# A change to a kernel

A Trainium2 kernel in raw Bass. Each change is traced through the code before it is run; then its result is given, and at the end why.

## The inputs

From the reference program:

~~~python
D_MODEL = 1024
BATCH = 1
SEQ = 256
DEPTH = 2
N_META = 16
BLOCK = 128
PAD = BLOCK - N_META
MLA_HEADS = 8
MLA_NOPE = 64
MLA_ROPE = 32
MLA_QK = MLA_NOPE + MLA_ROPE
MLA_V = 64
Q_LORA = 384
KV_LORA = 256
ROPE_BASE = 10000.0
FOX_HEADS = 8
FOX_DIM = 64
CONV_WIDTH = 3
D_FF = 4 * D_MODEL
EPS = 1e-6
NEG = -1e30
N_EVEN = (DEPTH + 1) // 2
N_ODD = DEPTH // 2
ATTN_SPLITS = (Q_LORA, KV_LORA, MLA_ROPE, FOX_HEADS * FOX_DIM, FOX_HEADS * FOX_DIM, FOX_HEADS * FOX_DIM, FOX_HEADS)
ATTN_IN = Q_LORA + KV_LORA + MLA_ROPE + 3 * FOX_HEADS * FOX_DIM + FOX_HEADS
MIX_OUT = MLA_HEADS * MLA_V + FOX_HEADS * FOX_DIM
N_MIXERS = 2
N_A = (DEPTH + 1) // 2
N_B = DEPTH // 2
CHUNK = 128
A_WIDTH = 2 * D_MODEL
A_GROUPS = 8
A_GDIM = A_WIDTH // A_GROUPS
B_WIDTH = 3 * D_MODEL // 2
B_HEADS = 6
B_HDIM = B_WIDTH // B_HEADS
B_CONV = 4
LRU_C = 8.0
D_FF_2 = 3 * D_MODEL
FFN_CONV = 3
_drawn_inputs = setup_inputs
def setup_inputs(seed=0):
    out = dict(first_inputs(seed))
    for name, value in second_inputs(seed + 1).items():
        if name != "x":
            out[name + "_2"] = value
    return out
def setup_inputs(seed=0):
    import zlib
    import numpy as np
    out = dict(_drawn_inputs(seed))
    spreads = {}
    factors = {'g_mix': 3.1,
     'g_mlp': 2.843,
     'g_cq': 8.0,
     'g_ckv': 8.0,
     'g_q_mla': 8.0,
     'g_k_mla': 8.0,
     'g_q_fox': 8.0,
     'g_k_fox': 8.0,
     'b_forget': 63.408,
     'a_v_gain_2': 55.352,
     'b_conv_b_2': 200.0,
     'b_b_a_2': 200.0,
     'b_b_x_2': 200.0,
     'f_conv_b_2': 55.832,
     'norm_mix_2': 7.354,
     'norm_ffn_2': 8.0,
     'a_b_s_2': 8.0,
     'b_w_a_2': 64.0,
     'b_w_x_2': 47.528,
     'b_lambda_2': 51.944,
     'b_w_in_2': 8.0,
     'b_conv_w_2': 8.0,
     'b_w_out_2': 8.0}
    for name, (base, spread) in spreads.items():
        noise = np.random.default_rng([zlib.crc32(name.encode()), seed]).standard_normal(out[name].shape)
        drawn = base * np.exp(spread * noise) if base else spread * noise
        out[name] = __import__('jax').numpy.asarray(drawn.astype(out[name].dtype))
    for name, factor in factors.items():
        out[name] = (out[name] * factor).astype(out[name].dtype)
    return out
~~~

## The kernel

This version passes the check below. Parts that the changes do not touch are left out, as marked.

~~~python
from contextlib import ExitStack
import numpy as np
import concourse.bass as bass
from concourse import mybir
F32 = mybir.dt.float32
F32R = mybir.dt.float32r
ACT = mybir.ActivationFunctionType
ALU = mybir.AluOpType
AX = mybir.AxisListType
P = 128
D = 1024
SEQ = 256
META = 16
T0 = SEQ + META
HALO = 2
C1 = META - HALO
T1 = T0 - C1
KT = D // P
HEADS = 8
NOPE, ROPE, QK, DV = 64, 32, 96, 64
# ... lines 21 to 41 left out
B_ORDER = [("x", 0), ("x", 1), ("x", 2), ("x", 3), ("x", 4), ("x", 5), ("r", 0), ("x", 6), ("x", 7), ("r", 1),
# ... lines 43 to 71 left out
        ph = Phase(name, units, blocks, tiles, u, t)
# ... lines 73 to 85 left out
    at, out = 0, {}
# ... lines 87 to 92 left out
K_IDENT, K_MASK, K_ONES, K_COS = 0, P, 2 * P, 3 * P
K_SIN = K_COS + T0
# ... lines 95 to 99 left out
K_MASK_D = K_DIAG + HEADS
NCONST = K_MASK_D + META
NSPREAD = 4
ATANH = [1.0 / 15, 1.0 / 13, 1.0 / 11, 1.0 / 9, 1.0 / 7, 1.0 / 5, 1.0 / 3]
def program(nc, x_in, w8, w6, params_in, consts_in, rows_in, pad_in, ws_in, bs_in, out):
    ph = plan()
    pcol, npar = param_columns()
    ctx = ExitStack()
    with ctx:
# ... lines 109 to 121 left out
        consts = keep("consts", [P, NCONST])
# ... lines 123 to 129 left out
        with ExitStack() as a:
            def part(name, shape, dt=F32):
                return a.enter_context(nc.sbuf_tensor(name, shape, dt))
            chi = part("chi", [P, KT, T0], F32R)
            clo = part("clo", [P, KT, T0], F32R)
            q_mla = part("q_mla", [P, HEADS, T0])
            k_mla = part("k_mla", [P, HEADS, T0])
# ... lines 137 to 150 stand in the diff
            q_diag = part("q_diag", [P, HEADS])
            q_d = part("q_d", [P, 2])
            q_part = part("q_part", [P, 4, HEADS])
        with ExitStack() as a:
            hhi1 = a.enter_context(nc.sbuf_tensor("hhi1", [P, NH1, T1], F32R))
            hlo1 = a.enter_context(nc.sbuf_tensor("hlo1", [P, NH1, T1], F32R))
            act1 = a.enter_context(nc.sbuf_tensor("act1", [P, 2, T1], F32))
            gate_c = a.enter_context(nc.sbuf_tensor("gate_c", [P, KT, T1], F32))
# ... lines 159 to 168 left out
        kv_root, k_pe, k_scaled, k_gain = extra[:, 3, :], extra[:, 5, :], extra[:, 4, :], extra[:, 2, :]
        k_cos, k_turned, k_square, k_rot = extra[:, 0, :], extra[:, 1, :], extra[:, 6, :], extra[:, 7, :]
# ... lines 171 to 176 stand in the diff
        c_sq_at = [wide3[:, x, :] for x in range(5)]
# ... lines 178 to 188 stand in the diff
        decay = work3[:, :].rearrange("p (t n) -> p t n", t=NB)
        def h_gate(t):
# ... lines 191 to 206 left out
        ps = ctx.enter_context(nc.psum_tensor("ps", [P, 8, 512], F32))
        ident = consts[:, K_IDENT:K_IDENT + P]
        mask = consts[:, K_MASK:K_MASK + P]
# ... lines 210 to 217 left out
        consts_in_done = sem("consts_in_done")
# ... lines 219 to 239 left out
        S = {}
        def s(name):
            if name not in S:
                S[name] = sem(name)
            return S[name]
        b_tiles = [(kind, f, i) for kind, f in B_ORDER for i in range(4 if kind == "r" else 1)]
        def b_bank(kind, f, i=0):
# ... lines 247 to 258 left out
        hid0, at = {}, 0
# ... lines 260 to 330 left out
        def x_rhs(kt, c0, t, hi=xhi, lo=xlo):
            return hi[:, kt, c0:c0 + t], lo[:, kt, c0:c0 + t]
        def pe_wide(pe, p, c0, t, segs, src, made_by, norm=None, after_attention=False):
            per = UB // segs
            ring = 4 if per >= 4 else 2
            ready, base, step = made_by
            def body(it, first):
                rnd = it + p.unit0 // UB
                for j in range(UB):
                    seg, jt = j % segs, j // segs
                    bank = jt % ring + (4 - ring)
                    if seg == 0 and not (after_attention and jt < 4):
                        pe.wait_ge(tile_free, it * per + (p.tile0 + jt - ring + 1))
                    o = ps[:, bank, 0:t]
                    outs = [(o, seg == 0 and b == 0, seg == segs - 1 and b == p.blocks - 1)
                            for b in range(p.blocks)]
                    rhs = [x_rhs(seg * p.blocks + b, c0, t, *src) for b in range(p.blocks)]
                    need = None
                    if first and jt == 0:
                        def need(b, seg=seg):
                            pe.wait_ge(ready, base + step * (seg * p.blocks + b + 1))
                    unit(pe, rnd, j, outs, rhs, need, p.shift).then_inc(unit_done, 1)
                    if first and norm is not None and j == 1:
                        pe_stats(pe, norm, c0, t)
            body(0, True)
            if p.bodies > 1:
                with pe.Fori(1, p.bodies) as i:
                    body(i, False)
# ... lines 359 to 521 left out
            def high(pr, slot):
                act.wait_ge(u_done, pr + (hid0[p.name] + 1))
                nc.scalar.activation(hhi2[:, pr, :], half[:, slot, :], ACT.Copy).then_inc(uhi_done, 1)
# ... lines 525 to 544 left out
        def pool_ffn_up(pool, p, layer):
            pairs = UB // 2
            gated, whole = s(f"ffn{layer}_gelu"), s(f"ffn{layer}_taps")
            def low(pr, slot):
                pool.wait_ge(uhi_done, pr + (hid0[p.name] + 1))
                nc.gpsimd.tensor_tensor(hlo2[:, pr, :], half[:, slot, :], hhi2[:, pr, :].bitcast(F32),
                                        ALU.subtract).then_inc(ulo_done, 1)
            def body(it, last):
                for i in range(pairs):
                    pr = it * pairs + i
# ... lines 555 to 563 left out
        def dve_log_sigmoid(dve, z, e, t1, t2, res, done, exp_asked, exp_done):
# ... lines 565 to 584 left out
            for k, op in enumerate(ops):
# ... lines 586 to 590 left out
        TL_FQ, TL_PE, TL_FK, TL_FV, TL_CKV, TL_CQ, TL_KN, TL_V, TL_Q = 0, 4, 5, 9, 13, 15, 18, 22, 26
        fox_tiles = [*range(TL_FQ, TL_PE), *range(TL_FK, TL_FV)]
        N_TL = 34
# ... lines 594 to 602 stand in the diff
        mean_done, four_set, inv_set, sel_done = s("mean_eps_done"), s("four_set"), s("inv_set"), s("sel_done")
        n_ss, n_root, n_inv, n_hi, n_lo = (s("head_stat"), s("head_root"), s("head_inverse"), s("head_inverse_hi"),
                                           s("head_inverse_lo"))
        n_sq = [s(f"head_square{n}") for n in range(4)]
        n_sp, fox_out, k_out, q_out = s("head_spread"), s("fox_normed"), s("k_normed"), s("q_normed")
        q_eps_step, q_scale = s("q_eps_step"), s("q_scale")
        qd_set, qd_done, d_done, pt0_done = s("q_pad_set"), s("q_pad_done"), s("d_turned"), s("prob_0_done")
# ... lines 610 to 634 left out
        vt_ps, vt_done = s("v_turned"), s("v_tok_done")
        fox_done = s("fox_rows_done")
        sc_done, mx_done, nb_done, ex_done = s("scores_done"), s("max_done"), s("minus_max"), s("exp_done")
        rc_done, pn_done, pt_ps, pt_done = s("sum_inverse"), s("prob_done"), s("prob_turned"), s("prob_t_done")
        pv_done, ohi_done, olo_done = s("pv_done"), s("ohi_done"), s("olo_done")
# ... lines 640 to 647 stand in the diff
        D1 = items.index(("d", 1))
        KEY_SPREAD = {5: 1, 6: 2, 7: 3}
        KEY_FINAL = {4: 0, 5: 1, 6: 2, 7: 3}
        Q_PARTS = [(0, range(-1, 3)), (0, range(3, 6)), (1, range(-1, 3)), (1, range(3, 6)), (2, range(-1, 6))]
        item_of = {i: j for j, (kind, i) in enumerate(items) if kind == "h"}
        def parts(j):
            if items[j][0] == "d":
                return [(META, 0, META)]
# ... lines 656 to 661 stand in the diff
            first = pcol["conv_w"][0]
            sp.dma_start(params[:, 0:first], params_in[:, 0:first]).then_inc(small_in, 16)
            def slabs(src, first, n, cols, rnd0):
                def body(i, wait=True):
                    for k in range(RAW):
                        if wait:
                            sp.wait_ge(wlo_done, i * UB + ((rnd0 - 1) * UB + 2 * k + 2))
                        sp.dma_start(raw[:, k, 0:cols], src[first + k + i * RAW]).then_inc(raw_full[k], 16)
                if rnd0 == 0:
                    half = UB * P
                    sp.dma_start(raw[:, 0, 0:half], src[0][:, 0:half]).then_inc(s("unit0_loaded"), 16)
                    sp.wait_ge(x_loaded[1], 16)
                    sp.dma_start(raw[:, 0, half:cols], src[0][:, half:cols]).then_inc(raw_full[0], 16)
                    for i in (0, 2, 3):
                        sp.wait_ge(x_loaded[i], 16)
                    sp.dma_start(raw[:, 1, 0:half], src[1][:, 0:half]).then_inc(s("unit2_loaded"), 16)
                    sp.dma_start(raw[:, 1, half:cols], src[1][:, half:cols]).then_inc(raw_full[1], 16)
                    sp.dma_start(raw[:, 2, 0:cols], src[2]).then_inc(raw_full[2], 16)
                    sp.dma_start(consts[:, :], consts_in).then_inc(consts_in_done, 16)
                    sp.dma_start(raw[:, 3, 0:cols], src[3]).then_inc(raw_full[3], 16)
# ... lines 682 to 690 left out
            at = {8: 0, 6: 0}
# ... lines 692 to 707 left out
        def _(pe):
# ... lines 709 to 719 left out
            def whole(u):
                bank = take()
                mm = unit(pe, u // UB, u % UB, [(ps[:, bank, 0:T0], b == 0, b == 7) for b in range(8)],
                          [x_rhs(b, 0, T0) for b in range(8)])
                mm.then_inc(unit_done, 1)
                if u == 4:
                    pe.wait_ge(consts_in_done, 16)
# ... lines 727 to 740 left out
            def fox_stats(n):
                pe.wait_ge(mean_done, 1)
                head_stat(6 + n, ones[:, 0:HEADS], mean_eps, start=True)
                for i in range(4):
                    pe.wait_ge(n_sq[n], i + 1)
                    mm = head_stat(6 + n, pair_cols(i), squares[:, 4 * n + i, :], stop=i == 3)
                mm.then_inc(n_ss, 1)
            def spread(n, i, bank):
                pe.wait_ge(sel_done, 1)
                pe.wait_ge(n_lo, n + 1)
                nc.tensor.matmul(ps[:, bank, 0:T0], sel[:, i * P:(i + 1) * P], inv[:, n % 2, :], start=True,
                                 stop=True).then_inc(n_sp, 1)
            def latent_stat():
                pe.wait_ge(four_set, 1)
# ... lines 755 to 761 stand in the diff
                pe.wait_ge(n_root, 2)
                pe.wait_ge(kpe_sq, 2)
                head_stat(7, consts[64:P, K_PE:K_PE + HEADS], k_square[64:P, :], start=True)
                for i in range(4):
                    pe.wait_ge(n_sq[2], i + 1)
                    mm = head_stat(7, pair_cols(i), k_sq_at[i], stop=i == 3)
                mm.then_inc(n_ss, 1)
            def q_stats(part):
                k, xs = Q_PARTS[part]
                pe.wait_ge(q_eps_step, 6 if k == 2 else 4)
                m = META if k == 2 else P
                for x in xs:
# ... lines 774 to 786 left out
                    mm = nc.tensor.matmul(ps[0:m, 6, 2 * P + part * HEADS:2 * P + (part + 1) * HEADS], lhs, rhs,
                                          start=x == xs[0], stop=x == xs[-1])
                if k == 2:
                    mm.then_inc(n_ss, 1)
            def turn_v(w, which):
                freed, n = tile_left((TL_V if w == 0 else TL_FV) + 3)
                pe.wait_ge(freed, n)
                for kt in which:
                    a, n = KEYS[kt]
                    if w:
                        bank = take_ring()
                    else:
                        bank = 6 + kt % 2
                        pe.wait_ge(n_root, 3)
                        pe.wait_ge(vt_done, 4 if kt == 2 else 3)
                    for i in range(4):
                        mm = nc.tensor.transpose(ps[0:n, bank, i * P:(i + 1) * P], v_fm[:, w, i, a:a + n], ident)
# ... lines 804 to 838 left out
            for u in (U_KN, U_V):
                pe.wait_ge(wlo_done, u + 1)
                for i in range(4):
                    bank = take()
                    o = ps[:, bank, 0:T0]
                    for kt in range(2):
# ... lines 845 to 849 left out
                        mm = nc.tensor.matmul(o, lo, xh, start=False, stop=kt == 1)
                    if i == 3:
                        mm.then_inc(unit_done, 1)
                    else:
                        mm.then_inc(inner, 1)
                if u == U_V:
                    k_stats()
            def query_tile(x):
                if x == 0:
                    pe.wait_ge(c_lo, 5)
                if x in (2, 3):
                    pe.wait_ge(vt_done, 5 - x)
# ... lines 862 to 864 left out
                bank = tile_bank(TL_Q + x)
                o = ps[:, bank, 0:T0]
                for kt in range(3):
# ... lines 868 to 873 left out
                    xh, xl = x_rhs(kt, 0, T0, chi, clo)
# ... lines 875 to 877 left out
                    mm = nc.tensor.matmul(o, lo, xh, start=False, stop=kt == 2)
                    if b == 7:
                        mm.then_inc(unit_done, 2 if u == U_Q + 2 else 1)
                    elif kt == 2:
                        mm.then_inc(inner, 1)
# ... lines 883 to 888 stand in the diff
                    pe.wait_ge(freed, n)
                if j >= 2:
                    pe.wait_ge(ex_done, parts_done(j - 1))
                if kind == "d":
                    _, k, rows, _, _ = heads[i * HEADS]
# ... lines 894 to 897 left out
                    for hd in range(HEADS):
                        nc.tensor.matmul(o, q_pad[0:rows, META * hd:META * (hd + 1)], k[0:rows, hd, 0:META],
                                         start=hd == 0, stop=False)
                    mm = nc.tensor.matmul(o, ident[0:META, 0:META], consts[0:META, K_MASK_D:K_MASK_D + META],
                                          start=False, stop=True)
                    mm.then_inc(sc_done, 1)
                    return
                q, k, rows, _, hd = heads[i]
                if i >= HEADS:
                    pe.wait_ge(q_out, hd + 1)
                    pe.wait_ge(k_out, 2 * hd + 2)
                for r, (n, a, z) in enumerate(parts(j)):
# ... lines 910 to 925 stand in the diff
                if 1 <= j < 6:
                    q_stats(j - 1)
# ... lines 928 to 961 stand in the diff
                else:
                    pe.wait_ge(k_out, 4 * i)
# ... lines 964 to 975 left out
            for st in range(4, NIT + 3):
                if st == D1 + 2:
                    turn(D1)
                if st < NIT:
                    scores(st)
                if st in KEY_SPREAD:
                    key_spread(KEY_SPREAD[st])
                if st < NIT + 2 and st != D1 + 2:
# ... lines 984 to 990 stand in the diff
            pe_wide(pe, ph["conv_out"], 0, SEQ, 1, (hhi1, hlo1), from_hidden("conv_out"))
            pe_wide(pe, ph["mlp1_up"], META, SEQ, 1, (xhi, xlo), from_x(3), norm=3)
            pe_wide(pe, ph["mlp1_down"], 0, SEQ, 4, (hhi1, hlo1), from_hidden("mlp1_down"))
            pe_wide(pe, ph["a_v"], META, SEQ, 1, (xhi, xlo), from_x(4), norm=4)
            def av_stat():
                pe.wait_ge(s("av_ssum"), NA + 1)
                for c in range(2):
                    mm = nc.tensor.matmul(ps[:, 4, c:c + 1], ssum[:, META + c * P:META + (c + 1) * P], ones[:, 0:1],
                                          start=True, stop=True)
                mm.then_inc(s("av_stat"), 1)
            for g in range(NA // 2):
# ... lines 1002 to 1005 left out
                for i in range(4):
                    mm = nc.tensor.transpose(ps[:, 5 + g % 2, i * P:(i + 1) * P],
                                             v_a[:, 4 * f + i, c * P:(c + 1) * P], ident)
                mm.then_inc(s("av_turned"), 1)
# ... lines 1010 to 1021 left out
            for f in range(NA):
                if f >= 4:
                    pe.wait_ge(s("sv_done"), f - 3)
                for c in range(2):
                    mm = nc.tensor.matmul(ps[:, 4 + f % 4, c * P:(c + 1) * P],
# ... lines 1027 to 1095 left out
        def _(dve):
# ... lines 1097 to 1145 left out
            def k_normed(i, o):
# ... lines 1147 to 1149 left out
                bank = 7
# ... lines 1151 to 1170 left out
            def peak(j):
                kind, i = items[j]
                b, sf = j % 2, soft[:, j % 2, :, :]
# ... lines 1174 to 1176 left out
                for r, (n, a, z) in enumerate(parts(j)):
                    nc.vector.tensor_reduce(sf[0:n, 0, r:r + 1], ps[0:n, b, a:z], AX.X, ALU.max).then_inc(mx_done, 1)
# ... lines 1179 to 1181 left out
                if kind == "d" and i == 1:
                    ins = nc.vector.tensor_tensor(sf[0:META, 1, 0:1], sf[0:META, 0, 0:1], q_d[0:META, 1:2], ALU.mult)
                elif kind == "h" and i >= HEADS:
                    ins = nc.vector.tensor_tensor(sf[:, 1, :], sf[:, 0, :], q_neg[:, 0:2, i - HEADS], ALU.mult)
                else:
                    ins = nc.vector.tensor_scalar(sf[:, 1, :], sf[:, 0, :], -NOPE ** -0.5, None, ALU.mult)
                ins.then_inc(nb_done, 1)
            def normal(j):
                sf = soft[:, j % 2, :, :]
                dve.wait_ge(ex_done, parts_done(j + 1))
# ... lines 1192 to 1205 stand in the diff
                if 1 <= st <= NIT:
                    normal(st - 1)
                if st in KEY_FINAL:
                    k_normed(KEY_FINAL[st], 0)
# ... lines 1210 to 1217 stand in the diff
                    step(t - TL_Q - 4)
                if t in (7, 11):
                    inverse_lo(t // 11)
                to(min(tile_unit[t], U_Q))
                src = ps[:, tile_bank(t), 0:T0]
# ... lines 1223 to 1237 left out
                if t == TL_PE:
                    nc.vector.tensor_tensor(logit, src[0:8, :], rstd[0:8, :], ALU.mult).then_inc(s("logit"), 1)
                    nc.vector.tensor_tensor(k_pe[64:128, :], src[64:128, :], rstd[64:128, :],
                                            ALU.mult).then_inc(tile_free, 1)
                elif TL_FV <= t < TL_CKV:
                    nc.vector.tensor_tensor(v_fm[:, 1, t - TL_FV, :], src, rstd[:, :], ALU.mult).then_inc(tile_free, 1)
                elif TL_CKV <= t < TL_KN:
# ... lines 1245 to 1247 left out
                    nc.vector.scalar_tensor_tensor(out=clo[:, kt, :], in0=src, scalar=g,
                                                   in1=chi[:, kt, :].bitcast(F32), op0=ALU.mult,
                                                   op1=ALU.subtract).then_inc(c_lo, 1)
                elif TL_V <= t < TL_Q:
                    if t == TL_V:
                        dve.wait_ge(c_rstd, 1)
                    nc.vector.tensor_tensor(v_fm[:, 0, t - TL_V, :], src, kv_rstd, ALU.mult).then_inc(tile_free, 1)
# ... lines 1255 to 1459 left out
        def _(act):
# ... lines 1461 to 1492 left out
            def roots(n):
                act.wait_ge(n_ss, n + 1)
                if n == 3:
# ... lines 1496 to 1498 left out
                    nc.scalar.activation(q_inv[:, 0:2, :], q_inv[:, 0:2, :], ACT.Sqrt, scale=1.0 / QK,
                                         bias=par("eps3")).then_inc(s("q_root"), 1)
                    nc.scalar.activation(q_inv[0:META, 2, :], q_inv[0:META, 2, :], ACT.Sqrt, scale=1.0 / QK,
                                         bias=par("eps3", rows=slice(0, META))).then_inc(n_root, 1)
# ... lines 1503 to 1505 left out
                bias = par("eps2", rows=slice(0, HEADS)) if n != 2 else 0.0
                nc.scalar.activation(rms[:, n % 2, :], ps[0:HEADS, 6 + (n in (1, 2)), 0:T0], ACT.Sqrt,
                                     scale=1.0 / (NOPE, NOPE, QK)[n], bias=bias).then_inc(n_root, 1)
            def inverse_hi(n):
# ... lines 1510 to 1514 left out
                nc.scalar.activation(inv[0:HEADS, n % 2, :], rms[:, n % 2, :], ACT.Copy).then_inc(n_hi, 1)
            def turned_v(w, which):
                for kt in which:
                    n = KEYS[kt][1]
# ... lines 1519 to 1570 stand in the diff
                    turned(D1)
                if st < NIT:
                    exps(st)
                if 2 <= st < NIT + 2 and st != D1 + 2:
# ... lines 1575 to 1582 stand in the diff
                    step(t - TL_Q - 4)
                to(min(u, U_Q))
                src = ps[:, tile_bank(t), 0:T0]
# ... lines 1586 to 1593 left out
                if t == 16:
                    act.wait_ge(c_ss, 1)
                    nc.scalar.activation(kv_root, ps[:, 6, 0:T0], ACT.Sqrt, scale=1.0 / 256,
                                         bias=par("eps2")).then_inc(c_root, 1)
# ... lines 1598 to 1611 left out
                if t in fox_tiles:
                    k = fox_tiles.index(t)
                    nc.scalar.activation(squares[:, k, :], src, ACT.Square).then_inc(n_sq[k // 4], 1)
                    nc.scalar.activation(wide3[:, k, :], src, ACT.Copy).then_inc(raw_read, 1)
# ... lines 1616 to 1713 left out
            for k in range(B_STEPS):
# ... lines 1715 to 1721 left out
                if kind == "r":
                    for i in range(4):
# ... lines 1724 to 1728 left out
                        if i < 2:
                            nc.scalar.activation(work1[:, t, :], src, ACT.Sigmoid,
                                                 bias=par("b_b_a", t)).then_inc(gate_free, 1)
                        else:
                            if t >= 2:
                                act.wait_ge(s("b_ix"), t - 1)
                            nc.scalar.activation(act2[:, t % 2, :], src, ACT.Sigmoid,
                                                 bias=par("b_b_x", t)).then_inc(gate_free, 1)
                if k >= 2 and k - 2 < len(B_ORDER) and B_ORDER[k - 2][0] == "x":
                    t = B_ORDER[k - 2][1]
                    act.wait_ge(u_done, hid0["b_x"] + t + 1)
                    nc.scalar.activation(hhi2[:, t, :], xb[:, t, :], ACT.Copy).then_inc(uhi_done, 1)
                for t in B_DECAY.get(k, ()):
# ... lines 1742 to 1744 left out
                    nc.scalar.activation(decay[:, t, :], work1[:, t, :], ACT.Exp, scale=L).then_inc(s("b_exp"), 1)
# ... lines 1746 to 1751 left out
                for t, n in B_GELU.get(k, ()):
                    act.wait_ge(tile_free, p.tile0 + sum(x[0] != "r" for x in B_ORDER[:B_AT["g", t + n - 1] + 1]))
                    nc.scalar.activation(h_gates(t, n), h_gates(t, n), ACT.Gelu_apprx_tanh).then_inc(s("b_gelu"), n)
                if k in B_HIGH:
                    t = B_HIGH[k]
                    act.wait_ge(u_done, hid0["b_in"] + t + 2)
                    nc.scalar.activation(hhi2[:, t:t + 2, :], xb[:, t:t + 2, :], ACT.Copy).then_inc(uhi_done, 2)
# ... lines 1759 to 1774 left out
        @block.gpsimd
        def _(pool):
# ... lines 1777 to 1783 stand in the diff
                pool.wait_ge(ssum_done, kt + 1)
# ... lines 1785 to 1790 stand in the diff
            c, z, t2, sq_e = fg_poly, logit, f_t2, f_t1
            nc.gpsimd.tensor_tensor(sq_e, e_z, e_z, ALU.mult).then_inc(c, 1)
            pool.wait_ge(c, 1)
            nc.gpsimd.tensor_scalar(t2, sq_e, ATANH[0], None, ALU.mult).then_inc(c, 1)
            at = 2
            for a in ATANH[1:]:
                pool.wait_ge(c, at)
                nc.gpsimd.tensor_scalar(t2, t2, a, None, ALU.add).then_inc(c, 1)
                pool.wait_ge(c, at + 1)
                nc.gpsimd.tensor_tensor(t2, t2, sq_e, ALU.mult).then_inc(c, 1)
                at += 2
            pool.wait_ge(c, at)
            nc.gpsimd.tensor_scalar(t2, t2, 1.0, -2.0, ALU.add, ALU.mult).then_inc(c, 1)
            pool.wait_ge(c, at + 1)
            nc.gpsimd.tensor_tensor(t2, t2, e_z, ALU.mult).then_inc(c, 1)
            nc.gpsimd.tensor_scalar(z, z, 0.0, None, ALU.min).then_inc(c, 1)
            pool.wait_ge(c, at + 3)
# ... lines 1808 to 1814 left out
            nc.gpsimd.tensor_scalar(k_gain[ab, :], k_scaled[ab, :], par("g_k_pe", rows=ab), None,
# ... lines 1816 to 1820 left out
            pool.wait_ge(kpe_step, 3)
            nc.gpsimd.tensor_tensor(k_rot[0:32, :], k_cos[a, :], k_turned[a, :], ALU.add).then_inc(k_turn, 1)
# ... lines 1823 to 1828 stand in the diff
            nc.gpsimd.tensor_scalar(q_eps, mean_eps, 6.0, None, ALU.mult).then_inc(c, 1)
            for x in range(3):
# ... lines 1831 to 1834 left out
            pad_slots = q_pad.rearrange("p (h n) -> p h n", h=HEADS)[:, :, 0:HALO]
            def pad_queries(q, rows, g):
                nc.gpsimd.tensor_copy(pad_slots[0:rows], q[0:rows, :, C1:NQ]).then_inc(qd_done, 1)
            nc.gpsimd.memset(q_pad, 0.0).then_inc(qd_set, 1)
            pool.wait_ge(qd_set, 1)
# ... lines 1840 to 1845 stand in the diff
                q_eps_step, 1)
            pool.wait_ge(n_sq[3], 6)
            nc.gpsimd.tensor_copy(sq_d[:, 1:7], q_sq[:, :, C1:NQ].unsqueeze(2).broadcast_to([P, 6, HEADS, HALO])).then_inc(
                q_eps_step, 1)
            for i in range(HEADS):
# ... lines 1851 to 1856 left out
                r = slice(32 * (i % 4), 32 * (i % 4) + 32)
# ... lines 1858 to 1862 left out
            pool.wait_ge(qd_done, 2)
            pool.wait_ge(s("q_stats_out"), 1)
# ... lines 1865 to 1870 stand in the diff
            for j in range(UB):
                pool.wait_ge(uhi_done, hid0["conv_in"] + j + 1)
                nc.gpsimd.tensor_tensor(hlo1[:, j, 0:SEQ], act1[:, j % 2, 0:SEQ], hhi1[:, j, 0:SEQ].bitcast(F32),
                                        ALU.subtract).then_inc(ulo_done, 1)
# ... lines 1875 to 1896 left out
            def low_u(k):
                pool.wait_ge(uhi_done, k + (hid0["a_u"] + 1))
                nc.gpsimd.tensor_tensor(hlo2[:, k, :], xg[:, k % 2, 0:SEQ], hhi2[:, k, :].bitcast(F32),
                                        ALU.subtract).then_inc(ulo_done, 1)
# ... lines 1901 to 1926 left out
    kt, nt = b.shape[:2]
# ... lines 1928 to 2007 left out
    consts = z((P, NCONST), f)
# ... lines 2009 to 2013 left out
    rows = z((40, NSPREAD, P), f)
    for hd in range(HEADS):
# ... lines 2016 to 2018 left out
        for at in (hd, 32 + hd):
# ... lines 2020 to 2026 left out
    for hd in range(HEADS):
# ... lines 2028 to 2048 left out
~~~

## The check

Each version is built for the chip and then run in the instruction-level simulator with its race detector on. The run must end, and the outputs must be finite and agree with the reference within bounds. A version can fail by a data race, a semaphore race, a deadlock, NaN or inf, wrong values, a read of memory that it has not written, or a refusal by the build. The simulator fills memory that was never written with NaN and refuses most reads of bytes that still belong to an earlier tile. The race detector takes semaphore waits and drains, with what follows from them, as order. Queue order serves between TensorE's matmuls and transposes, except in the row-tile case below; on another engine it does not order a compute instruction's write after an earlier compute instruction's read, whatever the distance. It also counts as data races, when nothing orders them, two engines on one PSUM bank and 32-partition quadrant, reads included; two matmuls from different row tiles of one tiling mode into one bank and quadrant; and two Pool instructions in which different Q7 cores both read or both write the same 16 partitions, the cores being counted from each operand's start partition. A wait on an engine's compute instruction covers its earlier compute instructions. Most reads of SBUF or PSUM bytes last written under another tensor's name are refused, padding included.

## Change 1, to the kernel above

~~~diff
--- before.py
+++ after.py
@@ -137,14 +137,15 @@
             q_fox = part("q_fox", [P, HEADS, T0])
             k_fox = part("k_fox", [P, HEADS, T0])
             v_fm = part("v_fm", [P, 2, 4, T0])
-            v_tok = part("v_tok", [P, 2, 3, 4 * P])
+            v_early = part("v_early", [P, 2, HEADS // 2, P])
+            v_main = part("v_main", [P, 2, 2, HEADS // 2, 3, P // 2])
             wide = part("wide", [P, HEADS * T0])
             extra = part("extra", [P, HEADS, T0])
             rs_c = part("rs_c", [P, 2, T0])
             rms = part("rms", [HEADS, 2, T0])
             sel = part("sel", [40, NSPREAD * P], F32R)
             inv = part("inv", [40, 2, T0], F32R)
-            four = part("four", [P, P])
+            mask_r = part("mask_r", [P, 2 * P], F32R)
             soft = part("soft", [P, 2, 4, 2])
             q_inv = part("q_inv", [P, 3, HEADS])
             q_neg = part("q_neg", [P, 3, HEADS])
@@ -171,6 +172,7 @@
         logit, e_z, f_t1, f_t2, f_log = (extra[0:HEADS, x, :] for x in (0, 1, 2, 4, 5))
         mean_eps, kv_rstd = rs_c[:, 0, :], rs_c[:, 1, :]
         squares = q_mla
+        four = extra[:, 7, 0:P]
         wide3 = wide[:, :].rearrange("p (h n) -> p h n", h=HEADS)
         k_pair, q_sq, q_rope, q_swap = early[:, 0:4, :], early[:, 4:10, :], early[:, 10:12, :], early[:, 12:14, :]
         q_eps = early[:, 14, :]
@@ -178,11 +180,15 @@
         k_sq_at = [wide3[:, x, :] for x in (5, 6, 7, 0)]
         flat_x = extra[:, :, :].rearrange("p h n -> p (h n)")
         NQ = C1 + HALO
-        prob_0 = [flat_x[0:META, x * T1:(x + 1) * T1] for x in range(2)]
+        prob_0 = flat_x[:, 0:2 * T1].rearrange("p (k n) -> p k n", k=2)
+        NPR, NPT = P + META + T0, HALO + 3 * P
+        prob = wide[:, 0:4 * NPR].rearrange("p (k n) -> p k n", k=4)
+        prob_t = [wide[:, 4 * NPR:4 * NPR + NPT], flat_x[:, 4 * T0:4 * T0 + NPT]]
         prob_d = [flat_x[0:META, 2 * T0 + x * META:2 * T0 + (x + 1) * META] for x in range(2)]
+        prob_q = [flat_x[0:META, 6 * T0 + x * META:6 * T0 + (x + 1) * META] for x in range(2)]
         q_pad = flat_x[:, 3 * T0:3 * T0 + HEADS * (META + HALO)]
         q_sq_d = flat_x[:, 3 * T0 + HEADS * (META + HALO):3 * T0 + HEADS * (META + HALO) + 7 * META]
-        sel_in = v_tok[0:40, 0, 0:2, :].rearrange("p a n -> p (a n)")[:, 0:NSPREAD * P]
+        sel_in = v_early[0:40, 0, :, :].rearrange("p a n -> p (a n)")
         v_a, v_atok = work1, work2[:, :].rearrange("p (c n) -> p c n", c=2)
         ws_s = work3[:, 0:2 * GROUPS * P].rearrange("p (c n) -> p c n", c=2)
         xb = work2[:, 0:NB * SEQ].rearrange("p (t n) -> p t n", t=NB)
@@ -594,9 +600,6 @@
         Q_KIND = ["nope", "nope", "rope", "nope", "nope", "rope", "swap", "swap"]
         Q_AT = [0, 1, 0, 2, 3, 1, 0, 1]
         tile_unit = (list(range(18)) + [U_KN] * 4 + [U_V] * 4 + [U_Q + (3 * hd + 2) // 8 for hd in range(HEADS)])
-        NPR, NPT = P + META + T0, 3 * P
-        prob = [wide[:, i * NPR:(i + 1) * NPR] for i in range(3)]
-        prob_t = [wide[:, 3 * NPR + i * NPT:3 * NPR + (i + 1) * NPT] for i in range(2)]
         KEYS = [(0, META), (META, P), (META + P, P)]
         c_ss, c_root, c_rstd = s("latent_stat"), s("latent_root"), s("latent_rstd")
         c_sq, c_hi, c_lo = s("latent_square"), s("latent_hi"), s("latent_lo")
@@ -640,8 +643,8 @@
         HALF = [slice(0, 64), slice(64, 128)]
         heads = [(q_fox, k_fox, FOX_K, 1, i) for i in range(HEADS)] + [(q_mla, k_mla, QK, 0, i) for i in range(HEADS)]
         NHD = len(heads)
-        items = ([("d", 0)] + [("h", i) for i in range(HEADS)] + [("h", HEADS), ("d", 1)]
-                 + [("h", HEADS + i) for i in range(1, HEADS)])
+        items = ([("d", 0)] + [("h", i) for i in range(HEADS + 2)] + [("d", 1)]
+                 + [("h", HEADS + i) for i in range(2, HEADS)])
         NIT = len(items)
         LATE_HI = {12: U_Q + 1, 14: U_Q + 2, 16: U_Q + 3}
         LATE_LO = {14: U_Q + 1, 16: U_Q + 2, 18: U_Q + 3}
@@ -656,6 +659,13 @@
             return [(P, 0, META + P), (P, META + P, NPR)]
         def parts_done(j):
             return sum(len(parts(x)) for x in range(j))
+        def prob_of(j):
+            kind, i = items[j]
+            return prob_q[i] if kind == "d" else prob[:, i % 4, :]
+        def second(j):
+            return items[j][0] == "h" and items[j][1] % 2 == 1
+        def early_turned(j):
+            return sum(items[x][0] == "d" or second(x) for x in range(j))
         block = ctx.enter_context(nc.Block())
         @block.sync
         def _(sp):
@@ -755,7 +765,7 @@
                 pe.wait_ge(n_root, 1)
                 pe.wait_ge(c_sq, 2)
                 o = ps[:, 6, 0:T0]
-                nc.tensor.matmul(o, four[:, :], mean_eps, start=True, stop=False)
+                nc.tensor.matmul(o, four, mean_eps, start=True, stop=False)
                 nc.tensor.matmul(o, ones, c_sq_at[0], start=False, stop=False)
                 nc.tensor.matmul(o, ones, c_sq_at[1], start=False, stop=True).then_inc(c_ss, 1)
             def k_stats():
@@ -883,6 +893,8 @@
             def scores(j):
                 kind, i = items[j]
                 b = j % 2
+                if j == 1:
+                    pe.wait_ge(s("mask_rounded"), 1)
                 if j == 0:
                     pe.wait_ge(fox_done, 32)
                     freed, n = tile_left(TL_V + 2)
@@ -910,16 +922,16 @@
                     o = ps[:, b, a:z]
                     nc.tensor.matmul(o, q[0:rows, hd, NQ + r * P:NQ + (r + 1) * P], k[0:rows, hd, 0:z - a], start=True,
                                      stop=False)
-                    mm = nc.tensor.matmul(ps[:, b, z - P:z], ident, mask, start=False, stop=True)
+                    mm = nc.tensor.matmul(ps[:, b, z - P:z], mask_r[:, 0:P], mask_r[:, P:2 * P], start=False, stop=True)
                 mm.then_inc(sc_done, 1)
             def turn(j):
                 kind, i = items[j]
-                pr = prob[j % 3]
+                pr = prob_of(j)
                 pe.wait_ge(pn_done, parts_done(j + 1))
                 if j == 0:
                     pe.wait_ge(vt_done, 6)
-                else:
-                    pe.wait_ge(pt0_done, j)
+                elif kind == "d" or second(j):
+                    pe.wait_ge(pt0_done, early_turned(j))
                 if j == 1:
                     freed, n = tile_left(TL_Q + 5)
                     pe.wait_ge(freed, n)
@@ -928,34 +940,40 @@
                 if j == 6:
                     pe.wait_ge(s("q_stats_out"), 2)
                 if kind == "d":
-                    nc.tensor.transpose(ps[0:META, 6, 0:META], pr[0:META, 0:META],
-                                        ident[0:META, 0:META]).then_inc(pt_ps, 1)
+                    nc.tensor.transpose(ps[0:META, 6, 0:META], pr, ident[0:META, 0:META]).then_inc(pt_ps, 1)
                     return
                 if i >= 2:
                     pe.wait_ge(pt_done, i - 1)
                 A, B = 0, META + P
-                for x, a in enumerate((A, B)):
-                    nc.tensor.transpose(ps[0:META, 6, x * P:(x + 1) * P], pr[:, a:a + META], ident)
+                if second(j):
+                    at = i % 4 * NPR
+                    for x, a in enumerate((A, B)):
+                        nc.tensor.transpose(ps[0:3 * META, 6, x * P:(x + 1) * P],
+                                            wide[:, at + a - 2 * META:at + a + META], ident)
+                    for x, a in enumerate((A, B)):
+                        nc.tensor.transpose(ps[0:META, 6, x * P:(x + 1) * P],
+                                            wide[:, at - NPR + a:at - NPR + a + META], ident)
                 for x, a in enumerate((A + META, B + META, B + META + P)):
                     mm = nc.tensor.transpose(ps[:, 2 + i % 2, x * P:(x + 1) * P], pr[:, a:a + P], ident)
                 mm.then_inc(pt_ps, 1)
             def values(i):
                 _, _, _, w, hd = heads[i]
-                b = 4 + i % 2
-                pt, pt0 = prob_t[i % 2], prob_0[i % 2]
+                k, o2 = divmod(i, 2)
+                pt, pt0 = prob_t[i % 2], prob_0[:, k % 2, :]
                 pe.wait_ge(pt_done, i + 1)
-                if i >= 2:
-                    pe.wait_ge(olo_done, i - 1)
+                if i >= 4 and o2 == 0:
+                    pe.wait_ge(olo_done, k - 1)
                 elif i == 0:
                     pe.wait_ge(tile_free, len(dve_tiles))
-                if i == HEADS:
-                    pe.wait_ge(d_done, HEADS + 1)
-                o = ps[64 * (hd % 2):64 * (hd % 2) + DV, b, 0:T1]
-                v = slice(hd * DV, (hd + 1) * DV)
-                nc.tensor.matmul(o, v_tok[0:META, w, 0, v], pt0, start=True, stop=False)
-                nc.tensor.matmul(o[:, HALO:T1], v_tok[:, w, 1, v], pt[:, 0:2 * P], start=False, stop=False)
-                nc.tensor.matmul(o[:, HALO + P:T1], v_tok[:, w, 2, v], pt[:, 2 * P:3 * P], start=False,
-                                 stop=True).then_inc(pv_done, 1)
+                    pe.wait_ge(s("prob_0_set"), 3)
+                o = ps[:, 4 + k % 2, 0:T1]
+                v = [v_main[:, w, kt, hd // 2, o2:o2 + 2, :] for kt in range(2)]
+                nc.tensor.matmul(o, v[0], pt[:, 0:T1], start=o2 == 0, stop=False)
+                mm = nc.tensor.matmul(o[:, HALO + P:T1], v[1], pt[:, T1:T1 + P], start=False, stop=False)
+                if o2:
+                    pe.wait_ge(d_done, i + 1)
+                    mm = nc.tensor.matmul(o, v_early[:, w, hd // 2, :], pt0, start=False, stop=True)
+                mm.then_inc(pv_done, 1)
             def key_spread(i):
                 if i == 0:
                     pe.wait_ge(vt_done, 5)
@@ -984,7 +1002,7 @@
                     turn(st - 2)
                 if items[st - 3][0] == "h":
                     values(items[st - 3][1])
-            pe_wide(pe, ph["attn_out"], C1, T1, 1, (chi, clo), (olo_done, 0, 2), after_attention=True)
+            pe_wide(pe, ph["attn_out"], C1, T1, 1, (chi, clo), (olo_done, 0, 1), after_attention=True)
             pe_wide(pe, ph["mlp0_up"], C1, T1, 1, (xhi, xlo), from_x(1), norm=1)
             pe_wide(pe, ph["mlp0_down"], 0, T1, 4, (hhi1, hlo1), from_hidden("mlp0_down"))
             pe_wide(pe, ph["conv_in"], C1, T1, 1, (xhi, xlo), from_x(2), norm=2)
@@ -1192,14 +1210,19 @@
                 nc.vector.reciprocal(sf[:, 3, :], sf[:, 2, :]).then_inc(rc_done, 1)
                 dve.wait_ge(rc_done, j + 1)
                 for r, (n, a, z) in enumerate(parts(j)):
-                    pr = prob[j % 3][0:n, a:z]
+                    pr = prob_of(j)[0:n, a:z]
                     nc.vector.tensor_scalar(pr, pr, sf[0:n, 3, r:r + 1], None, ALU.mult).then_inc(pn_done, 1)
-            def low(i):
-                w, hd = heads[i][3:5]
-                rows, t = HALF[hd % 2], 4 * (1 - w) + hd // 2
-                dve.wait_ge(ohi_done, i + 1)
-                nc.vector.tensor_tensor(clo[rows, t, C1:T0], ps[rows, 4 + i % 2, 0:T1],
-                                        chi[rows, t, C1:T0].bitcast(F32), ALU.subtract).then_inc(olo_done, 1)
+            def low(k):
+                w, hd = heads[2 * k][3:5]
+                kt = 4 * (1 - w) + hd // 2
+                dve.wait_ge(ohi_done, k + 1)
+                nc.vector.tensor_tensor(clo[:, kt, C1:T0], ps[:, 4 + k % 2, 0:T1],
+                                        chi[:, kt, C1:T0].bitcast(F32), ALU.subtract).then_inc(olo_done, 1)
+            def high(k):
+                w, hd = heads[2 * k][3:5]
+                dve.wait_ge(pv_done, 2 * k + 2)
+                nc.vector.tensor_copy(chi[:, 4 * (1 - w) + hd // 2, C1:T0],
+                                      ps[:, 4 + k % 2, 0:T1]).then_inc(ohi_done, 1)
             def step(st):
                 if st < NIT:
                     peak(st)
@@ -1210,8 +1233,11 @@
                     k_normed(KEY_FINAL[st], 1)
                 if st == 8:
                     query_scale()
-                if st >= 4 and items[st - 4][0] == "h":
-                    low(items[st - 4][1])
+                if st >= 4 and second(st - 4):
+                    k = items[st - 4][1] // 2
+                    if 2 * k >= HEADS:
+                        high(k)
+                    low(k)
             dve.wait_ge(s("soft_set"), 3)
             for t in range(N_TL):
                 if t >= TL_Q + 4:
@@ -1519,52 +1545,62 @@
                     k = 3 * (1 - w) + kt
                     act.wait_ge(vt_ps, k + 1)
                     if k == 0:
-                        act.wait_ge(sel_done, 1)
+                        act.wait_ge(s("v_meta_set"), 1)
                     bank = 4 + k % 2 if w else 6 + kt % 2
-                    nc.scalar.activation(v_tok[0:n, w, kt, :], ps[0:n, bank, :], ACT.Copy).then_inc(vt_done, 1)
+                    src = ps[:, bank, :].rearrange("p (k o n) -> p k o n", k=HEADS // 2, o=2)
+                    if kt == 0:
+                        nc.scalar.activation(v_early[0:META, w, :, 0:P // 2], src[0:META, :, 0, :],
+                                             ACT.Copy).then_inc(s("v_early_done"), 1)
+                        nc.scalar.activation(v_early[2 * META:3 * META, w, :, P // 2:P], src[0:META, :, 1, :],
+                                             ACT.Copy).then_inc(vt_done, 1)
+                    else:
+                        nc.scalar.activation(v_main[:, w, kt - 1, :, 0:3:2, :], src, ACT.Copy).then_inc(vt_done, 1)
             def exps(j):
                 kind, i = items[j]
                 b, sf = j % 2, soft[:, j % 2, :, :]
                 act.wait_ge(nb_done, j + 1)
-                if j >= 3:
-                    act.wait_ge(pt_ps, j - 2)
+                if kind == "h" and i >= 4:
+                    act.wait_ge(pt_ps, item_of[i // 2 * 2 - 3] + 1)
                 for r, (n, a, z) in enumerate(parts(j)):
                     scale = NOPE ** -0.5
                     if kind == "d" and i == 1:
                         scale = q_d[0:META, 0:1]
                     if kind == "h" and i >= HEADS:
                         scale = q_inv[:, r, i - HEADS:i - HEADS + 1]
-                    nc.scalar.activation(prob[j % 3][0:n, a:z], ps[0:n, b, a:z], ACT.Exp, bias=sf[0:n, 1, r:r + 1],
+                    nc.scalar.activation(prob_of(j)[0:n, a:z], ps[0:n, b, a:z], ACT.Exp, bias=sf[0:n, 1, r:r + 1],
                                          scale=scale, accum_out=sf[0:n, 2, r:r + 1]).then_inc(ex_done, 1)
             def halo(i):
-                hd = heads[i][4]
+                hd, r = heads[i][4], slice(2 * META * (i % 2), 2 * META * (i % 2) + META)
                 d = prob_d[i // HEADS][:, HALO * hd:HALO * (hd + 1)]
-                nc.scalar.activation(prob_0[i % 2][:, 0:HALO], d, ACT.Copy).then_inc(d_done, 1)
+                nc.scalar.activation(prob_0[r, i // 2 % 2, 0:HALO], d, ACT.Copy).then_inc(d_done, 1)
             def turned(j):
                 kind, i = items[j]
                 act.wait_ge(pt_ps, j + 1)
+                if j == 0:
+                    act.wait_ge(s("prob_0_set"), 3)
                 if kind == "d":
                     nc.scalar.activation(prob_d[i], ps[0:META, 6, 0:META], ACT.Copy).then_inc(pt0_done, 1)
-                    act.wait_ge(pt0_done, j + 1)
-                    if i == 1:
-                        halo(HEADS)
+                    act.wait_ge(pt0_done, early_turned(j + 1))
                     return
                 if i >= 2:
                     act.wait_ge(pv_done, i - 1)
-                nc.scalar.activation(prob_0[i % 2][:, HALO:T1], ps[0:META, 6, 0:2 * P], ACT.Copy).then_inc(pt0_done, 1)
+                if second(j):
+                    nc.scalar.activation(prob_0[0:3 * META, i // 2 % 2, HALO:T1], ps[0:3 * META, 6, 0:2 * P],
+                                         ACT.Copy).then_inc(pt0_done, 1)
                 if j == 5:
                     nc.scalar.activation(q_part[:, :, :], ps[:, 6, 2 * P:2 * P + 4 * HEADS].rearrange(
                         "p (t h) -> p t h", t=4), ACT.Copy).then_inc(s("q_stats_out"), 1)
                     nc.scalar.activation(q_inv[0:META, 2, :], ps[0:META, 6, 2 * P + 4 * HEADS:2 * P + 5 * HEADS],
                                          ACT.Copy).then_inc(s("q_stats_out"), 1)
-                if i != HEADS:
+                if second(j) and i < HEADS:
+                    halo(i - 1)
                     halo(i)
-                nc.scalar.activation(prob_t[i % 2], ps[:, 2 + i % 2, 0:3 * P], ACT.Copy).then_inc(pt_done, 1)
-            def high(i):
-                w, hd = heads[i][3:5]
-                rows = HALF[hd % 2]
-                act.wait_ge(pv_done, i + 1)
-                nc.scalar.activation(chi[rows, 4 * (1 - w) + hd // 2, C1:T0], ps[rows, 4 + i % 2, 0:T1],
+                nc.scalar.activation(prob_t[i % 2][:, HALO:HALO + 3 * P], ps[:, 2 + i % 2, 0:3 * P],
+                                     ACT.Copy).then_inc(pt_done, 1)
+            def high(k):
+                w, hd = heads[2 * k][3:5]
+                act.wait_ge(pv_done, 2 * k + 2)
+                nc.scalar.activation(chi[:, 4 * (1 - w) + hd // 2, C1:T0], ps[:, 4 + k % 2, 0:T1],
                                      ACT.Copy).then_inc(ohi_done, 1)
             def step(st):
                 if st == D1 + 2:
@@ -1575,8 +1611,8 @@
                     turned(st - 2)
                 if st == 7:
                     roots(3)
-                if st >= 3 and items[st - 3][0] == "h":
-                    high(items[st - 3][1])
+                if st >= 3 and second(st - 3) and items[st - 3][1] < HEADS:
+                    high(items[st - 3][1] // 2)
             for t in range(N_TL):
                 u = tile_unit[t]
                 if TL_Q + 4 <= t <= TL_Q + 6:
@@ -1777,7 +1813,7 @@
             pool_clear(pool, 0)
             nc.gpsimd.memset(inv[:, :, :].bitcast(F32), 0.0).then_inc(inv_set, 1)
             pool.wait_ge(s("sqrt_ready"), 1)
-            nc.gpsimd.memset(four[:, :], 4.0).then_inc(four_set, 1)
+            nc.gpsimd.memset(four, 4.0).then_inc(four_set, 1)
             pool.wait_ge(xlo_done, KT)
             for kt in range(KT):
                 pool.wait_ge(sq_done, kt + 1)
@@ -1785,6 +1821,9 @@
                 nc.gpsimd.tensor_tensor(ssum[:, :], ssum[:, :], first_sq[kt], ALU.add).then_inc(ssum_done, 1)
             pool.wait_ge(rows_loaded, 16)
             nc.gpsimd.tensor_copy(sel[:, :], sel_in).then_inc(sel_done, 1)
+            pool.wait_ge(sel_done, 1)
+            nc.gpsimd.memset(v_early[:, :, :, :], 0.0).then_inc(s("v_meta_set"), 1)
+            nc.gpsimd.memset(v_main[:, :, :, :, 1, :], 0.0).then_inc(s("v_pad_set"), 1)
             pool.wait_ge(ssum_done, 9)
             nc.gpsimd.tensor_scalar(mean_eps, ssum[:, :], 64.0 * EPS / D, None, ALU.mult).then_inc(mean_done, 1)
             pool.wait_ge(fg_e, 1)
@@ -1823,6 +1862,11 @@
             pool.wait_ge(k_turn, 1)
             nc.gpsimd.tensor_tensor(k_rot[a, :], k_cos[a, :], k_turned[a, :], ALU.add).then_inc(k_turn, 1)
             pool.wait_ge(k_turn, 2)
+            pool.wait_ge(consts_in_done, 16)
+            nc.gpsimd.tensor_copy(mask_r[:, :], consts[:, K_IDENT:K_IDENT + 2 * P]).then_inc(s("mask_rounded"), 1)
+            pool.wait_ge(s("mask_rounded"), 1)
+            nc.gpsimd.memset(prob_0[:, :, :], 0.0).then_inc(s("prob_0_set"), 1)
+            pool.wait_ge(s("prob_0_set"), 1)
             pool.wait_ge(c_sq, 5)
             pool.wait_ge(unit_done, TL_KN)
             c = q_eps_step
@@ -1840,6 +1884,9 @@
             pool.wait_ge(fox_out, 16)
             pool.wait_ge(fox_done, 32)
             pad_queries(q_fox, FOX_K, 0)
+            pool.wait_ge(n_ss, 3)
+            for x in range(2):
+                nc.gpsimd.memset(prob_t[x][:, 0:HALO], 0.0).then_inc(s("prob_0_set"), 1)
             sq_d = q_sq_d.rearrange("p (t h n) -> p t h n", t=7, h=HEADS)
             pool.wait_ge(q_eps_step, 4)
             nc.gpsimd.tensor_copy(sq_d[:, 0], q_eps[:, C1:NQ].unsqueeze(1).broadcast_to([P, HEADS, HALO])).then_inc(
@@ -1865,6 +1912,13 @@
             for k in range(2):
                 nc.gpsimd.tensor_tensor(q_inv[:, k, :], q_part[:, 2 * k, :], q_part[:, 2 * k + 1, :],
                                         ALU.add).then_inc(s("q_stats_sum"), 1)
+            pool.wait_ge(pt0_done, early_turned(D1 + 1))
+            for i in range(HEADS, NHD):
+                hd, r = heads[i][4], slice(2 * META * (i % 2), 2 * META * (i % 2) + META)
+                if i % 2 == 0:
+                    pool.wait_ge(pv_done, i - 2)
+                nc.gpsimd.tensor_copy(prob_0[r, i // 2 % 2, 0:HALO],
+                                      prob_d[1][:, HALO * hd:HALO * (hd + 1)]).then_inc(d_done, 1)
             pool_residual(pool, ph["attn_out"], 1, 1, C1, T1)
             pool_hidden(pool, ph["mlp0_up"], hhi1, hlo1, act1, T1)
             pool_residual(pool, ph["mlp0_down"], 4, 2, C1, T1)
~~~

### Trace

1. Hunks in order.
- Allocation: `v_tok` gives way to `v_early` [P,2,4,128] and `v_main` [P,2,2,4,3,64]; `four` gives way to `mask_r` (F32R, 256 columns).
- `four` aliases `extra[:, 7, 0:P]`, the `k_rot` slot.
- `prob_0` spans 128 partitions; `prob` has 4 slots in `wide`; `prob_t[0]` lies in `wide`, `prob_t[1]` and `prob_q` in `extra`; `sel_in` moves to `v_early`.
- `items`: D1 moves from 10 to 11; helpers `prob_of`, `second`, `early_turned`.
- PE: mask matmul from `mask_r`; `turn` does the bank 6 transposes for a head pair; `values` accumulates a pair in bank 4+k%2; `attn_out` step 1.
- DVE: `low(k)` per pair, `high(k)` for k≥4.
- ACT: `turned_v`, `exps`, `halo`, `turned`, `high` rewritten.
- Pool: memsets (`v_meta_set`, `v_pad_set`, `prob_0_set`), `mask_r` copy, MLA halo copies on `d_done`.

2. Sizes. T0=272, T1=258, NPR=416, NPT=386. `wide` holds 2176; 4·416+386=2050 fits. In `flat_x`: `prob_0` 0..516, `prob_d` 544..576, `q_pad` 816..960, `q_sq_d` 960..1072, `prob_t[1]` 1088..1474 (slots 4, 5), `prob_q` 1632..1664 (slot 6), all disjoint. SBUF: `v_tok` 3072 words; new 1024+3072; `mask_r` adds 128 words net. Growth is 4608 bytes per partition; the total cannot be formed from the printed lines.

3. Is `four` still read when `k_rot` overwrites slot 7? Its reader is `latent_stat` on PE (ends with `c_ss`). The writer is Pool `tensor_tensor(k_rot[0:32, :], ...)` after `pool.wait_ge(kpe_step, 3)`. The lines raising `kpe_step` and Pool's waits at 1808 to 1820 are left out. The verdict cannot rest on this pair.

4. `v_early`: `pool.wait_ge(sel_done, 1)` puts the memset after the `sel_in` read. ACT waits `v_meta_set` at k==0 before writing rows 0:16 and 32:48. PE reads all 128 rows after `turn(0)` waits `vt_done` 6. Zeros meet zero or finite rows of `pt0`. This pair is ordered.

5. `v_pad_set` is incremented and no printed line waits on it. Is `memset(v_main[:, :, :, :, 1, :], 0.0)` ordered before PE reads it? `values(0)` waits `prob_0_set` 3, raised by later Pool instructions, and a wait on an engine's compute instruction covers its earlier compute instructions. ACT writes `0:3:2`, slots 0 and 2, other bytes. The lhsT `o2:o2+2` is [V_even,0] for o2=0 and [0,V_odd] for o2=1, so even heads land on partitions 0:64 and odd on 64:128, as `HALF` did.

6. `memset(prob_0)` covers `extra` slots 0 and 1 (`k_cos`, `k_turned`, `logit`, `e_z`). `pool.wait_ge(k_turn, 2)` precedes it, covering Pool's reads of these. `mask_r` is written under its own name after `consts_in_done`; `scores(1)` waits `mask_rounded`. `scores(0)` is of kind "d" and uses `ident`. Both operands are F32R, of the kind already used for `sel` and `inv`.

7. The `prob_t` memsets. `prob_t[0][:, 0:2]` is `wide` column 1664..1666, inside `wide3[:, 6]` (1632..1904), which is `k_sq_at[1]`, read by `k_stats`. `prob_t[1][:, 0:2]` is slot 4 (`k_scaled`, `f_t2`). `n_ss` reaches 3 at the end of `k_stats` (two `fox_stats` first), and `pool.wait_ge(n_ss, 3)` closes the PE read. Raw fox reads of `wide3` precede `fox_out` 16, also waited. `k_scaled` is read by Pool before its own `k_turn` waits. Is `prob_0_set` 3 met unambiguously? Increments are 1 (waited by Pool), then two more; waits are at 1 and 3 only, so yes.

8. `prob_q[0]` lies in slot 6, `k_square`, read by `k_stats` at rows 64:128; `prob_q` uses rows 0:16. No shared bytes. On PE, `k_stats` also precedes `scores(0)`, which `exps(0)` follows through `nb_done`.

9. `prob` slots. Head i uses slot i%4. Its previous user i-4 is last read by the turn of its pair's odd head. `exps` waits `pt_ps ≥ item_of[i//2*2-3]+1`: i=4,5 give head 1 (item 2, count 3); i=12 gives head 9 (item 10, count 11); i=14 gives head 11 (item 13, count 14). `pt_ps` order: PE issues `turn(D1)` at st=13, after turn 10 at st=12, so counts follow j. `turn(2)` is at st=4, `exps(5)` at st=5: no cycle.

10. The wide transposes. i=1: at=416; A reads `wide` 384..432, B reads 528..576. The extra 32 columns are the tail of head 0's probabilities and head 1's part A columns 112..144, both written and normalised: `pn_done ≥ parts_done(j+1)`. i=3: at=1248, reads 1216..1264, slot 2's tail, head 2. Rows 32:48 get the odd head's meta keys; the second pair of transposes overwrites rows 0:16 with the even head; rows 16:32 hold finite values against zero rows of `v_early`. All start at partition 0 with 128 input rows, so queue order serves. fp32 transposes overwrite and nothing accumulates there; `q_stats` opens its group with start and finishes it contiguously.

11. Bank 6 against ACT. `turn` waits `pt0_done ≥ early_turned(j)` for "d" or second items: j=2→1, j=4→2, j=10→5, j=11→6, j=13→7. Each is the preceding ACT read of bank 6. But `q_stats(j-1)` writes bank 6 in turns j=1..5, and for j=1,3,5 the `pt0_done` wait is gone. j=1: does `q_stats(0)` collide with ACT `turned(0)` reading `ps[0:META, 6, 0:META]`? `turn(1)` waits `pn_done ≥ parts_done(2)`=3, `freed` for TL_Q+5, and line 925 (context inside the hunk is `pe.wait_ge(freed, n)`); `q_stats` waits `q_eps_step` and lines 774 to 786, left out.

12. The ACT order decides it. ACT step st runs `exps(st)` then `turned(st-2)`. `turned(0)` runs at st=2, after `exps(2)`. `turn(1)` knows `normal(1)`, which knows `exps(1)` only. For j=3: `pn_done` covers `exps(3)` (ACT st=3), `pt_done ≥ 1` (i=2) covers `turned(1)`, st=3. `turned(2)` runs at ACT st=4 and reads `ps[0:48, 6, 0:256]`. PE earlier waits: `scores(5)` waits `ex_done ≥ parts_done(4)`, `exps(3)`; `values(0)` at st=4 waits `pt_done` 1; DVE's `peak(4)` adds `scores(4)` only. Nothing printed covers `turned(2)`. So `q_stats(2)` writes `ps[0:128, 6, 272:280]` unordered with ACT's read of bank 6, quadrants 0 and 1. The Trainium skill, PSUM — Partial Sum Buffer, states that different columns of one bank and quadrant still collide. Before the change `pe.wait_ge(pt0_done, j)` closed this for every j≥1. j=5 repeats it against `turned(4)`: `pt_done ≥ 3` covers `turned(3)` only.

13. Could the left-out waits in `q_stats` close it? They lie unchanged from a version where `pt0_done` gave the order; their content is unseen, and the printed lines give no order.

14. Remaining counts. `d_done`: ACT gives 8 by `turned(8)`, Pool 9..16 after `pt0_done` 7, which follows them on ACT. `values(9)` at PE st=13 waits `d_done` 10, after `turn(D1)` is issued: no deadlock. Pool's `pv_done ≥ i-2` frees the slot. `olo_done` counts 8 pairs, matching step 1 of `attn_out`; `ohi_done` passes from ACT (1..4) to DVE after `low(3)`.

15. Weighing. Layout, counts and arithmetic close. The open fault is the PE write by `q_stats` into bank 6 at j=1, 3, 5 against ACT's `turned` reads, unordered on every schedule since `elif kind == "d" or second(j)` drops the wait. The `four`/`k_rot` alias is a lesser unknown of the same class. The forecast is a data race on PSUM bank 6.

Verdict before the run: it fails with a data race (chance of passing: 25 in 100).

### Result

The version failed with a data race.

~~~text
PsumBankConflict: PSUM bank conflict (core 0): PE WRITE(ps) and the earlier Activation READ(ps) both use PSUM bank 6, partitions 0-31, and nothing orders them: the earlier instruction is Activation instruction #109 and engine PE is only synchronized with Activation instructions through #106.
Prior Instruction I-11887 : ACT Activation wait:S[prob_0_set]>=3 out=[dt.float32@extra_set+544:[[2176, 16], [1, 16]]] in=[dt.float32@ps_set+3072:[[4096, 16], [1, 16]], 0, 1, 0] func=ActivationFunctionType.Copy  update:S[prob_0_done]++1
Current Instruction I-1200 :  PE Matmult wait:S[q_eps_step]>=4 out=[dt.float32@ps_set+3328:[[4096, 128], [1, 8]]] in=[dt.float32@consts_set+984:[[1016, 128], [1, 8]], dt.float32@early_set+3824:[[4352, 128], [1, 128]]] start_tensor_calc=True stop_tensor_calc=False tile_size=(128, 128) tile_position=(0, 0) 
~~~

## Trying a fix

Steps 11 and 12 found it: the message is their j=1 case, `q_stats(0)` writing at 3328 (bank 6, column 256) against `turned(0)` reading at 3072. The repair must restore a `pt0_done` wait for every j≥1, including j=3 and 5, counted by `early_turned(j)`.

~~~diff
--- before.py
+++ after.py
@@ -931,5 +931,5 @@
                 if j == 0:
                     pe.wait_ge(vt_done, 6)
-                elif kind == "d" or second(j):
+                else:
                     pe.wait_ge(pt0_done, early_turned(j))
                 if j == 1:
~~~

The counts for j=1, 3 and 5 become 1, 2 and 3, reached by `turned(0)`, `turned(2)` and `turned(4)`, one ACT stage before each `turn`, so no cycle appears. `turned(0)` needs `prob_0_set` 3, whose printed Pool waits do not need `turn(1)`. Memory is unchanged. The main risk is a later fault hidden by this one, in the `d_done` copies, the pair accumulation or the values, though their printed counts close. Chance of passing: 77 in 100.

The patched version failed with a data race.

~~~text
RaceCondition: Serialization hazard (Pool instruction with Q7 core 0 writing SBUF partitions 32-47 then Pool instruction with Q7 core 2 writing SBUF partitions 32-47): the earlier instruction is Pool instruction #75 and engine Pool is only synchronized with Pool instructions through #71 when the current instruction issues; two Q7 cores both reading, or both writing, the same 16 SBUF partitions at the same time can corrupt data and hang the Pool engine (seen on trn2 hardware). Make the Pool engine wait for the earlier instruction's completion before it issues the current one.
Earlier instruction:
I-14856 :  PL TensorCopy out=[dt.float32@extra_set+69890:[[2176, 16], [1, 2]]] in=[dt.float32@extra_set+574:[[2176, 16], [1, 2]]]  update:S[d_turned]++1
Current instruction:
[cut]
~~~

### A second try, on top of the first

The PSUM fault is gone and a second one it hid shows; the first cause stands. The message is cut before the current instruction. The earlier one writes `extra` at 69890 = 32·2176 + 258, so `prob_0[32:48, 1, 0:2]`, from 574 = 560 + 2·7: the copy for i=15, Pool #75. Its operands start at partition 32 for output and 0 for input, so core 0 writes 32-47. The next full-width Pool write, likely in `pool_residual`, uses core 2 there. Pool is synchronized through #71, the copy for i=11, as `pv_done` 12 follows `d_done` 12; nothing covers #72 to #75. The change's MLA copy loop set this off. The repair must make Pool wait for its last copy: `d_done` reaches 8 from ACT plus 8 from Pool, so `NHD`. After the loop one wait covers every later Pool instruction.

~~~diff
--- before.py
+++ after.py
@@ -1920,4 +1920,5 @@
                 nc.gpsimd.tensor_copy(prob_0[r, i // 2 % 2, 0:HALO],
                                       prob_d[1][:, HALO * hd:HALO * (hd + 1)]).then_inc(d_done, 1)
+            pool.wait_ge(d_done, NHD)
             pool_residual(pool, ph["attn_out"], 1, 1, C1, T1)
             pool_hidden(pool, ph["mlp0_up"], hhi1, hlo1, act1, T1)
~~~

The count 16 needs all ACT and Pool copies, and both kinds are issued before anything that depends on later Pool work, so no cycle arises. The wait stands between #75 and the following Pool writes, whatever they wait on. Inside the loop every copy writes and reads with core 0. The run had already passed the copies' start. What remains is the tail: the last heads, `attn_out` and the values, whose printed counts close. Chance of passing: 85 in 100.

The patched version passed the check.

With the first wait alone the run got past the PSUM fault and stopped at the Pool fault; with both waits the check passes. The second wait was not tested without the first, and the patched version was not run on a chip. They cure both faults and keep the change. "a `pt0_done` wait for every j≥1" asks too much: beyond the waits kept, bank 6 needs it at j=1, 3, 5. At j=7, 9, 14, 16 `else:` orders the turn after ACT's copy where bank 6 does not need it. At j=12 it adds no order: `values(9)`, issued before `turn(12)`, already waits for `d_done` 10, and Pool's copies follow `pt0_done` 7. "likely in `pool_residual`" guesses at left-out lines; the patch does not need it.

## Why change 1 failed

The kernel before the change protected these lines with `pe.wait_ge(pt0_done, j)` for every j≥1. The rule stands in the check and in the Trainium skill, PSUM — Partial Sum Buffer: two engines on one bank and 32-partition quadrant collide even on disjoint columns. By that page a chip raises `PSUM_COLLISION` and can return wrong data if the two accesses overlap in time (not run).

The second fault has its rule in the check too: different Q7 cores may not both read, or both write, the same 16 partitions unless a wait or an explicit drain on Pool orders them, and Pool's queue order is neither.

The trace in hindsight. Steps 11 and 12 decided the first fault, and both hold. The j=3 and j=5 pairs are not reported, but the patched version covers them. Step 13 left open the waits in `q_stats`; the message shows that they give no order for the j=1 pair. Step 3 rested on left-out lines for `four` over `k_rot`; the patched version leaves that alias as it is and passes, so the checker accepts it. Step 14 counted `d_done` and the slot's release but did not ask which Q7 core writes partitions 32-47, which is where the second fault lay.

To carry over. When a wait on a PSUM bank's reader is narrowed to some loop trips, list every writer of that bank in the skipped trips, including those on other columns, and check that each still has an order after the other engine's last read of that bank and quadrant. When a copy moves to Pool with an output that starts at another partition, count the Q7 cores from that start, and check for a wait before any later Pool instruction that writes those partitions with another core. Count the cores for the input in the same way, against later reads.
